# A change to a kernel

A Trainium2 kernel in raw Bass. Each change is traced through the code before it is run; then its result is given, and at the end why.

## The inputs

From the reference program:

~~~python
D_MODEL = 1024
BATCH = 1
SEQ = 512
DEPTH = 1
GM_WIDTH = D_MODEL // 2
GM_GROUPS = 8
GM_CHUNK = 128
DIL_PAIRS = ((128, 1), (512, 4), (2048, 16))
N_DIL = len(DIL_PAIRS)
HEADS_PER_GROUP = 8
HEAD_DIM = 64
ATT_WIDTH = HEADS_PER_GROUP * HEAD_DIM
N_ATT_HEADS = N_DIL * HEADS_PER_GROUP
ATT_BLOCK = 128
NEG_INF = -1e30
REL_BUCKETS = 32
REL_MAX_EXACT = 16
REL_MAX_DIST = 2048
N_EXPERTS = 32
TOP_K = 4
D_EXPERT = D_MODEL
SWIGLU_LIMIT = 7.0
SWIGLU_ALPHA = 1.702
MOE_BLOCK = 128
DN_ALPHA = (2 * DEPTH) ** 0.25
DN_BETA = (8 * DEPTH) ** -0.25
LN_EPS = 1e-5
UV_COLS = 2 * GM_WIDTH
QKV_COLS = N_DIL * 3 * ATT_WIDTH
GATE_COLS = 2 * D_MODEL
IN_COLS = UV_COLS + QKV_COLS + GATE_COLS
_first_inputs = first_inputs
_narrow_inputs = first_inputs
GRID_W = 64
CTX_LEN = 256
M_HEADS = 4
M_DH = 128
M_W = M_HEADS * M_DH
M_CHUNK = 128
CONV_W = 3
N_GATES = 4 * M_HEADS
A_HEADS = 8
A_KV = 2
A_REP = A_HEADS // A_KV
A_DH = 64
A_W = A_HEADS * A_DH
A_KVW = A_KV * A_DH
Q_BLOCK = 128
def setup_inputs(seed=0):
    out = dict(first_inputs(seed))
    for name, value in second_inputs(seed + 1).items():
        if name != "x":
            out[name + "_2"] = value
    return out
def setup_inputs(seed=0):
    import zlib
    import numpy as np
    out = dict(_drawn_inputs(seed))
    spreads = {}
    factors = {'conv_b_2': 64.0, 'mh_norm_w_2': 3.776}
    for name, (base, spread) in spreads.items():
        noise = np.random.default_rng([zlib.crc32(name.encode()), seed]).standard_normal(out[name].shape)
        drawn = base * np.exp(spread * noise) if base else spread * noise
        out[name] = __import__('jax').numpy.asarray(drawn.astype(out[name].dtype))
    for name, factor in factors.items():
        out[name] = (out[name] * factor).astype(out[name].dtype)
    return out
~~~

## The kernel

This version passes the check below. Parts that the changes do not touch are left out, as marked.

~~~python
from contextlib import ExitStack
import numpy as np
import concourse.bass as bass
from concourse import mybir
ALU = mybir.AluOpType
ACT = mybir.ActivationFunctionType
F32 = mybir.dt.float32
I32 = mybir.dt.int32
U32 = mybir.dt.uint32
AX_X = mybir.AxisListType.X
P = 128
T = 512
NT = T // P
D = 1024
KD = D // P
W = 512
HALVES = D // W
ALPHA = 2.0 ** 0.25
# ... lines 19 to 34 left out
MH, MD = 4, 128
PH, NK, PK = 8, 128, 16
PAIRS = PH * PK
NRING = 10
# ... lines 39 to 46 left out
def build(nc, A, K, out, dram):
    with ExitStack() as ctx:
# ... lines 49 to 52 left out
        mod = sb("mod", [P, 6 * D])
        x = sb("x", [P, NT, D])
        ps = ctx.enter_context(nc.psum_tensor("ps", [P, 8, W], F32))
# ... lines 56 to 58 left out
        with ExitStack() as early:
            wt = sb("wt", [P, NUNIT, 2, D], c=early)
            s_w = [nc.alloc_semaphore(f"e_w{u}") for u in range(NUNIT)]
# ... lines 62 to 68 left out
                hT = sb("hT", [P, KD, T], c=first)
# ... lines 70 to 76 left out
        mix = sb("mix", [P, NT, D])
        uv = sb("uv", [P, NRING, 2, D])
        with ExitStack() as second:
# ... lines 80 to 85 left out
            S = dict(ct=parts[0], va=parts[1].rearrange("p (t h c) -> p t h c", t=NA, h=MH), ko=parts[2],
# ... lines 87 to 96 left out
def first_mix(nc, A, K, dram, ident, tri, mod, x, ps, yT, hT, qkv, ring, mT, gB, s_wb):
# ... lines 98 to 117 left out
    with ExitStack() as ctx:
        def sb(name, shape, dt=F32):
            return ctx.enter_context(nc.sbuf_tensor(name, shape, dt))
        def sem(name):
            return take(nc, "f_" + name)
        with ExitStack() as ctx2:
# ... lines 124 to 170 left out
            s_part = sem("part")
# ... lines 172 to 187 left out
            s_hT = sem("hT")
# ... lines 189 to 199 left out
            s_sc = sem("sc")
# ... lines 201 to 234 left out
            with nc.Block() as block:
# ... lines 236 to 260 left out
                    def weights(n):
                        name = names[n]
                        if n >= NB:
                            sp.wait_ge(s_full, 4 * (n - NB + 1))
                        if name[:2] == "wa":
                            src = A["w_branch_a"].rearrange("(k p) n -> p k n", p=P)[:, :, int(name[2]) * W:(int(name[2]) + 1) * W]
                        else:
                            j = 11 + 2 * (name[1] == "b") + int(name[2]) if name[0] == "g" else n
                            src = A["w_in_units"][j].rearrange("p (k w) -> p k w", k=KD)
                        sp.dma_start(ring[:, n % NB, 0:src.shape[1]], src).then_inc(s_landed[n % NB], 16)
# ... lines 271 to 360 left out
                def _(pe):
# ... lines 362 to 393 left out
                    def project(m):
# ... lines 395 to 404 left out
                        for k in range(kt):
# ... lines 406 to 416 left out
                            else:
                                lhs, rhs = hT[:, k, j * P:(j + 1) * P], w
# ... lines 419 to 502 left out
                def _(act):
                    def root(n):
                        act.wait_ge(s_var, n)
                        act.activation(sd, sd, ACT.Sqrt).then_inc(s_sd, 1)
# ... lines 507 to 581 left out
                def _(dve):
                    count = [0]
                    def link(ins):
                        count[0] += 1
                        ins.then_inc(s_dve, 1)
                        dve.wait_ge(s_dve, count[0])
# ... lines 588 to 595 left out
                    def normalise(dst, src, t):
                        link(dve.tensor_scalar(dst, src, mv[:, t, 0:1], rstd[:, t:t + 1], ALU.subtract, ALU.mult))
# ... lines 598 to 748 left out
def first_merge(nc, A, K, dram, ident, tri, mod, x, ps, yT, hT, ring, mT, gB, blocks, pos, w4, wt, s_w, s_wb):
    PAD = 16
    with ExitStack() as ctx:
        def sb(name, shape, dt=F32):
            return ctx.enter_context(nc.sbuf_tensor("g_" + name, shape, dt))
        def sem(name):
            return take(nc, "g_" + name)
# ... lines 756 to 774 left out
        mv = small[:, 0:8].rearrange("p (t a) -> p t a", t=NT)
        st = small[:, 8:20].rearrange("p (a b) -> p a b", a=2)
        rstd = small[:, 20:24]
# ... lines 778 to 782 left out
        s_const, s_back, s_full, s_gate, s_branch, s_mix = (sem(n) for n in ("const", "back", "full", "gate", "branch", "mix"))
        s_dve, s_var, s_sd, s_h2, s_turn, s_h2T = (sem(n) for n in ("dve", "var", "sd", "h2", "turn", "h2T"))
        s_lg, s_ex, s_exp, s_mask, s_rank, s_pos, s_rows = (sem(n) for n in ("lg", "ex", "exp", "mask", "rank", "pos", "rows"))
        with nc.Block() as block:
# ... lines 787 to 867 left out
            def _(act):
                def root(n):
                    t = n // 2
                    act.wait_ge(s_var, n + 1)
                    act.activation(sd[:, t:t + 1], sd[:, t:t + 1], ACT.Sqrt).then_inc(s_sd, 1)
# ... lines 873 to 889 left out
            def _(dve):
                count = [0]
                def link(ins):
                    count[0] += 1
                    ins.then_inc(s_dve, 1)
                    dve.wait_ge(s_dve, count[0])
# ... lines 896 to 917 left out
                def choose(t):
                    dve.wait_ge(s_lg, t + 1)
                    link(dve.tensor_tensor(lg[:, t, :], ps[:, 2 * t, 0:NE], br[:, :], ALU.add))
                    link(dve.max(v8[:, t, :], lg[:, t, :]))
                    link(dve.max_index(i8[:, t, :], v8[:, t, :], lg[:, t, :]))
                    link(dve.tensor_copy(i8f[:, t, :], i8[:, t, :]))
                    link(dve.tensor_tensor(oh[:, t], iot[:, 0:NE].unsqueeze(1).broadcast_to([P, TOPK, NE]),
                                           i8f[:, t, 0:TOPK].unsqueeze(2).broadcast_to([P, TOPK, NE]), ALU.is_equal))
                    dve.tensor_reduce(mask[:, t, :], oh[:, t].rearrange("p k e -> p e k"), AX_X, ALU.add).then_inc(s_mask, 1)
# ... lines 927 to 972 left out
def experts(nc, A, K, dram, ident, ps, blocks, wt, s_w):
    with ExitStack() as ctx:
        def sb(name, shape, dt=F32):
            return ctx.enter_context(nc.sbuf_tensor("e_" + name, shape, dt))
        def sem(name):
            return take(nc, "e_" + name)
# ... lines 979 to 988 left out
        G, U, Y, XT, AT = range(5)
# ... lines 990 to 994 left out
        s_at, s_aT, s_y, s_out, s_dve, s_go = (sem(n) for n in ("at", "aTs", "y", "out", "dve", "go"))
# ... lines 996 to 998 left out
        with nc.Block() as block:
# ... lines 1000 to 1140 left out
            def _(dve):
                def body(i, first):
                    count = [0]
                    def link(ins):
                        count[0] += 1
                        ins.then_inc(s_dve, 1)
                        dve.wait_ge(s_dve, i * CHAIN + count[0])
# ... lines 1148 to 1173 left out
                def scaled(i):
                    dve.wait_ge(s_mm[11], i * 2 + 4)
                    dve.wait_ge(s_out, i * 32 + 32)
                    dve.tensor_tensor(yb[:, :], ps[:, Y, :], bias[:, 3, :], ALU.add).then_inc(s_y, 1)
# ... lines 1178 to 1187 left out
def second_project(nc, A, K, dram, ident, mod, x, ps, S, mix, pos, w4):
# ... lines 1189 to 1205 left out
    with ExitStack() as ctx:
        def sb(name, shape, dt=F32):
            return ctx.enter_context(nc.sbuf_tensor("p_" + name, shape, dt))
        def sem(name):
            return take(nc, "p_" + name)
        ring = sb("ring", [P, NSLOT, KD, W])
        hT = sb("hT", [P, KD, T])
# ... lines 1213 to 1223 left out
        mv = small[:, 0:8].rearrange("p (t a) -> p t a", t=NT)
        st = small[:, 8:20].rearrange("p (a b) -> p a b", a=2)
        rstd = small[:, 20:24]
# ... lines 1227 to 1231 left out
        s_h, s_ht, s_hT, s_full, s_free = sem("h"), sem("ht"), sem("hT"), sem("full"), sem("free")
        s_bg = sem("bg")
        s_dve, s_zp, s_conv, s_ct, s_kt, s_kc = sem("dve"), sem("zp"), sem("conv"), sem("ct"), sem("kt"), sem("kc")
        with nc.Block() as block:
            @block.sync
            def _(sp):
# ... lines 1238 to 1240 left out
                def weights(n):
                    (c0, width), slot = units[n]
                    sp.dma_start(ring[:, slot, :, 0:width], A["w_in_2"].rearrange("(k p) n -> p k n", p=P)[:, :, c0:c0 + width]
                                 ).then_inc(s_landed[slot], 16)
# ... lines 1245 to 1280 left out
            def _(pe):
# ... lines 1282 to 1291 left out
                def project(m):
                    n, kind, j, a = outputs[m]
                    (_, width), slot = units[n]
                    pe.wait_ge(s_landed[slot], 16 * seen[n])
                    if m >= NBANK:
                        pe.wait_ge(s_free, m - NBANK + 1)
                    for k in range(KD):
                        if kind == "z":
                            lhs = ring[:, slot, k, j * P:(j + 1) * P]
                            rhs = hTc[:, k, :] if a else hT[:, k, :]
                        else:
                            at = (hTc, j - NT) if j >= NT else (hT, j)
                            lhs, rhs = at[0][:, k, at[1] * P:(at[1] + 1) * P], ring[:, slot, k, 0:width]
                        last = nc.tensor.matmul(ps[:, m % NBANK, 0:rhs.shape[1]], lhs, rhs, start=(k == 0), stop=(k == KD - 1))
                    last.then_inc(s_full, 1)
# ... lines 1307 to 1334 left out
            def _(act):
                def scaled(t):
                    act.wait_ge(s_y[t], 16 * TOPK)
                    for k in range(TOPK):
                        last = act.activation(y[t % 2][:, k, :], y[t % 2][:, k, :], ACT.Copy, scale=w4[:, t, k:k + 1])
                    last.then_inc(s_sc, 1)
                def root(t):
                    act.wait_ge(s_var, t + 1)
                    act.activation(sd[:, t:t + 1], sd[:, t:t + 1], ACT.Sqrt).then_inc(s_sd, 1)
# ... lines 1344 to 1412 left out
            def _(dve):
                count = [0]
                def link(ins):
                    count[0] += 1
                    ins.then_inc(s_dve, 1)
                    dve.wait_ge(s_dve, count[0])
                def combined(t):
# ... lines 1420 to 1439 left out
                    dve.tensor_tensor(h[:, t % 2], h[:, t % 2], mod[:, 0:D], ALU.add).then_inc(s_h, 1)
                dve.wait_ge(s_modc, 16)
                dve.wait_ge(s_cx, 16)
                for i in range(NTC):
                    link(dve.tensor_tensor(h[:, i], h[:, i], modc[:, D:2 * D], ALU.mult))
                    dve.tensor_tensor(h[:, i], h[:, i], modc[:, 0:D], ALU.add).then_inc(s_h, 1)
# ... lines 1446 to 1460 left out
def second_heads(nc, A, K, dram, ident, tri, mod, ps, S, mix, s_wout):
    AHEADS, AKV, REP = 8, 2, 4
# ... lines 1463 to 1466 left out
    with ExitStack() as ctx:
        def sb(name, shape, dt=F32):
            return ctx.enter_context(nc.sbuf_tensor("h_" + name, shape, dt))
        def sem(name):
            return take(nc, "h_" + name)
        ct = S["ct"].rearrange("p (f t) -> p f t", f=8)
        zr, va, kt, om = S["zr"], S["va"], S["kt"], S["om"]
# ... lines 1474 to 1492 left out
        mh = sb("mh", [P, MH * MD])
        st = sb("st", [P, NT, MH, 6])
        mv = sb("mv", [P, NT * MH, 2])
        rs = sb("rs", [P, NT * MH])
        hm = mix[:, :, 0:MH * MD]
# ... lines 1498 to 1504 left out
        qT = sb("qT", [P, REP, T])
        kT = sb("kT", [P, TA])
        kw = qT[:, :, :].rearrange("p r t -> p (r t)").rearrange("p (b u s) -> p b u s", b=2, u=8)
# ... lines 1508 to 1515 left out
        s_cum, s_aa, s_ab, s_ar, s_ek, s_xk, s_eq, s_xq, s_wsc = (sem(n) for n in (
            "cum", "aa", "ab", "ar", "ek", "xk", "eq", "xq", "wsc"))
# ... lines 1518 to 1524 stand in the diff
        def logs(c):
# ... lines 1526 to 1529 left out
        def three(base, b):
            n = min(3, 8 - 3 * b)
            return slice(3 * b, 3 * b + n), ps[:, base + b, 0:n * (MD + 1)].rearrange("p (u c) -> p u c", u=n)
        def both(n):
# ... lines 1534 to 1536 left out
        with nc.Block() as block:
            @block.sync
            def _(sp):
                sp.dma_start(negm[:, :, :], K["negm"]).then_inc(s_load, 16)
                sp.dma_start(mh[:, :], A["mh_norm_w_2"].unsqueeze(0).broadcast_to([P, MH * MD])).then_inc(s_load, 16)
# ... lines 1542 to 1545 left out
                for u in range(2):
                    sp.dma_start(S["flat"][:, u * KD * W:(u + 1) * KD * W], A["w_out_2_units"][u]).then_inc(s_wout[u], 16)
            @block.gpsimd
            def _(pool):
                count = [0]
                def link(ins):
                    count[0] += 1
                    ins.then_inc(s_pool, 1)
                    pool.wait_ge(s_pool, count[0])
# ... lines 1555 to 1564 left out
                for t in range(NT):
                    for grp in range(3):
# ... lines 1567 to 1571 left out
                        for j, (z, w) in enumerate(((0, cos), (1, sin), (0, sin), (1, cos))):
                            last = pool.tensor_tensor(rt[:, j, 0:n], v[:, z], w, ALU.mult)
                        link(last)
# ... lines 1575 to 1580 stand in the diff
                    if i >= 2:
                        pe.wait_ge(s_ar, i - 1)
# ... lines 1583 to 1586 left out
                def products(i):
                    for d, hh in units():
                        t = steps[i][d]
                        last = nc.tensor.matmul(ps[:, d, hh * P:(hh + 1) * P], ct[:, hh, t * P:(t + 1) * P],
                                                ct[:, MH + hh, t * P:(t + 1) * P], start=True, stop=True)
# ... lines 1592 to 1636 left out
                pe.wait_ge(s_qk, 1)
# ... lines 1638 to 1642 left out
                last.then_inc(s_tq, 1)
                pe.wait_ge(s_qT, 1)
# ... lines 1645 to 1685 left out
            def _(act):
# ... lines 1687 to 1734 left out
                def exponentials(n):
                    act.wait_ge(s_am, n + 1)
                    if n >= 2:
                        act.wait_ge(s_at, n - 1)
                        act.wait_ge(s_rd, n - 1)
                    for g in range(AKV):
                        last = act.activation(pr[:, n % 2, g, :], both(n)[:, g * TA:(g + 1) * TA], ACT.Exp, scale=DH ** -0.5,
                                              bias=mxq[:, n % 2, g:g + 1], accum_out=dn[:, n % 2, g:g + 1])
                    last.then_inc(s_ae, 1)
# ... lines 1744 to 1756 left out
            def _(dve):
                count = [0]
                def link(ins):
                    count[0] += 1
                    ins.then_inc(s_dve, 1)
                    dve.wait_ge(s_dve, count[0])
# ... lines 1763 to 1840 left out
                dve.tensor_scalar(wsc[:, :, :], eq[:, 0], MD ** -0.5, None, ALU.mult).then_inc(s_wsc, 1)
                def decayed(c):
# ... lines 1843 to 1845 left out
                    dve.scalar_tensor_tensor(at, ps[:, 0:2, :], MD ** -0.5, at, ALU.mult, ALU.mult).then_inc(s_s, 1)
# ... lines 1847 to 1887 left out
                dve.tensor_scalar(rs[:, :], mv[:, :, 1], LN_EPS, None, ALU.add).then_inc(s_var, 1)
# ... lines 1889 to 1895 left out
                def denominators(n):
# ... lines 1897 to 1899 left out
                    dve.reciprocal(rd[:, n % 2, :], dn[:, n % 2, :]).then_inc(s_rd, 1)
                def outputs(t):
                    dve.wait_ge(s_ao, 2 * REP * (t + 1))
                    dve.tensor_copy(mix[:, t, MH * MD:], ps[:, 6 + t % 2, :]).then_inc(s_av, 1)
# ... lines 1904 to 1906 left out
                for n in range(PAIRS2):
# ... lines 1908 to 1910 left out
                    dve.tensor_copy(pT[:, n % 2].rearrange("p j q -> p (j q)"), both(n)).then_inc(s_aT, 1)
                    if n + 1 < PAIRS2:
                        denominators(n + 1)
                    if n + 2 < PAIRS2:
# ... lines 1915 to 1927 stand in the diff
NUNIT = 12
FIRST = NBLK + 1
ORDER = (0, 2, 1, 3)
def route_peer(nc, A, K, dram, ident, tri, mod, x, ps, mix, out, uv, s_wout):
    BATCH = PK
    NBATCH = NT * PH
    NR, ND, G = NRING, 8, 4
    TOTAL = NBATCH * BATCH
    HW = 2 * NK
    KEYS, WOUT = 5, 6
    SHIFT = NR - WOUT
    with ExitStack() as ctx:
        def sb(name, shape, dt=F32):
            return ctx.enter_context(nc.sbuf_tensor("q_" + name, shape, dt))
        def sem(name):
            return take(nc, "q_" + name)
        hT = sb("hT", [P, KD, T])
        wq = sb("wq", [P, 2, KD, HW])
        keysT = sb("keysT", [P, 2 * PH, NK])
        qT = sb("qT", [P, 2, T])
        sc = sb("sc", [P, 2, NT, 2, NK])
        ysum = sb("ysum", [P, 2, D])
# ... lines 1950 to 1969 left out
        wout = uv[:, 0:SHIFT].rearrange("p n a d -> p (n a d)").rearrange("p (u k w) -> p u k w", u=2, k=KD)
        ln1 = ysum
        tmp = mod[:, 0:D].rearrange("p (b c) -> p b c", b=2)
        junk = mod[:, 0:2 * D].rearrange("p (a d) -> p a d", a=2)
        fin = mod[:, 2 * D:3 * D]
# ... lines 1975 to 1977 left out
        mv = small[:, 0:8].rearrange("p (t a) -> p t a", t=NT)
        st = small[:, 8:20].rearrange("p (a b) -> p a b", a=2)
        rstd = small[:, 20:24]
        sd = small[:, 24:28]
        s_keys, s_ln1, s_ln2, s_tm, s_tT, s_kt, s_kT = (sem(n) for n in ("keys", "ln1", "ln2", "tm", "tT", "kt", "kT"))
        s_wq = [sem(f"wq{u}") for u in range(2)]
        s_full, s_mix, s_h, s_q, s_qe, s_sc, s_se = (sem(n) for n in ("full", "mix", "h", "q", "qe", "sc", "se"))
        s_u, s_v, s_ge, s_w, s_dg, s_f0, s_ev = (sem(n) for n in ("u", "v", "ge", "w", "dg", "f0", "ev"))
# ... lines 1986 to 1991 stand in the diff
            return (tri if n % ND < ND // 2 else spare)[:, n % (ND // 2), :]
        def tile_of(k):
            return ORDER[k % NT]
# ... lines 1995 to 2000 left out
        last_head = NT * (PH - 1)
        with nc.Block() as block:
            @block.sync
            def _(sp):
                sp.dma_start(keys, A["peer_keys_2"].rearrange("h a k d -> k (h a) d")).then_inc(s_keys, 16)
                for h in range(2):
                    sp.dma_start(wq[:, h].rearrange("p k w -> p (k w)"), A["peer_wq_2_units"][h]).then_inc(s_wq[h], 16)
                sp.dma_start(ln1[:, 0, :], A["ln1_g_2"].unsqueeze(0).broadcast_to([P, D])).then_inc(s_ln1, 16)
                sp.dma_start(ln1[:, 1, :], A["ln1_b_2"].unsqueeze(0).broadcast_to([P, D])).then_inc(s_ln1, 16)
                sp.dma_start(iot[:, :], K["iota"].unsqueeze(0)[:, 0:PK].broadcast_to([P, PK])).then_inc(s_iot, 16)
                for h in range(2, PH):
                    sp.wait_ge(s_q, NT if h == 2 else q_done(h - 2, 1))
                    sp.dma_start(wq[:, h % 2].rearrange("p k w -> p (k w)"), A["peer_wq_2_units"][h]).then_inc(s_wq[h % 2], 16)
                    if h == 2:
                        sp.wait_ge(s_h, NT)
                        sp.dma_start(ln2[:, 0, :], A["ln2_g_2"].unsqueeze(0).broadcast_to([P, D])).then_inc(s_ln2, 16)
                        sp.dma_start(ln2[:, 1, :], A["ln2_b_2"].unsqueeze(0).broadcast_to([P, D])).then_inc(s_ln2, 16)
                for i in range(NT):
                    sp.wait_ge(s_fin, i + 1)
                    sp.dma_start(out.rearrange("(t p) d -> t p d", p=P)[ORDER[i]], x[:, ORDER[i], :]).then_inc(s_out, 16)
# ... lines 2021 to 2033 stand in the diff
                                            in_=A["peer_uv"],
                                            in_offset=bass.IndirectOffsetOnAxis(ap=picks[:, n:n + 1], axis=0)
# ... lines 2036 to 2072 stand in the diff
                    pe.wait_ge(s_wq[h % 2], 16 * (h // 2 + 1))
                    pe.wait_ge(s_se, scores_done(h - 1))
                    for k in range(KD):
                        last = nc.tensor.matmul(ps[:, 6 + c, :], wq[:, h % 2, k, c * NK:(c + 1) * NK], hT[:, k, :],
                                                start=(k == 0), stop=(k == KD - 1))
                    last.then_inc(s_q, 1)
                def scores(h):
                    pe.wait_ge(s_qe, q_done(h, 1))
                    for i, t in enumerate(ORDER):
                        for c in range(2):
                            last = nc.tensor.matmul(ps[:, 6 + i // 2, (2 * (i % 2) + c) * NK:(2 * (i % 2) + c + 1) * NK],
                                                    qT[:, c, t * P:(t + 1) * P], keysT[:, 2 * h + c, :], start=True, stop=True)
                    last.then_inc(s_sc, 1)
                for i in range(NT):
                    for k in range(4):
# ... lines 2088 to 2108 stand in the diff
                    if j == 0 and t >= 2 and k >= 2:
                        pe.wait_ge(s_ev, k // 2)
                    fresh = j == 0 and (h == 0 or t >= 2)
                    closing = j == BATCH - 1 and (h == PH - 1 or t >= 2)
                    pe.wait_ge(s_uv[n % NR], 16 * (n // NR + 1))
                    pe.wait_ge(s_dg, n + 1)
                    for c in range(2):
# ... lines 2116 to 2126 stand in the diff
                def keep(m):
# ... lines 2128 to 2134 stand in the diff
                    act.wait_ge(s_var, i + 1)
                    act.activation(sd[:, t:t + 1], sd[:, t:t + 1], ACT.Sqrt).then_inc(s_sd, 1)
                def first_queries(i):
                    t = ORDER[i]
# ... lines 2139 to 2147 stand in the diff
                    act.copy(qT[:, c, :], ps[:, 6 + c, :]).then_inc(s_qe, 1)
                def scores(h):
# ... lines 2150 to 2152 left out
                    act.copy(sc[:, h % 2].rearrange("p (a i) c k -> p a (i c k)", a=2), ps[:, 6:8, :]).then_inc(s_se, 1)
                def exponentials(k):
                    act.wait_ge(s_g, k + 1)
                    act.activation(gt[:, k % 4, :], gt[:, k % 4, :], ACT.Exp, accum_out=gs[:, k % 4:k % 4 + 1]).then_inc(s_ex, 1)
                for m in range(NT):
                    keep(m)
                act.wait_ge(s_kt, 1)
# ... lines 2160 to 2194 stand in the diff
                root(2 * NT - 1)
            @block.vector
            def _(dve):
# ... lines 2198 to 2204 left out
                        dve.wait_ge(s_link, done[0])
                def link(ins):
# ... lines 2207 to 2217 stand in the diff
                    for a in range(2):
                        last = dve.bn_stats(st[:, a, :], x[:, t, a * W:(a + 1) * W])
# ... lines 2220 to 2234 stand in the diff
                    if part == 0:
                        dve.wait_ge(s_se, k + 1 if k < NT else scores_done(k // NT))
                        for c in range(2):
                            mark(dve.max(v16[:, c, 0:8], lists[c]))
                    elif part == 1:
                        for c in range(2):
                            mark(dve.max_index(i16[:, c, 0:8], v16[:, c, 0:8], lists[c]))
                    elif part == 2:
# ... lines 2243 to 2262 left out
                    elif part == 9:
                        mark(dve.max_index(p16[:, 8:16], t16[:, 8:16], cand2))
                        if k >= 4:
                            dve.wait_ge(s_w, (k - 3) * (BATCH // G))
                        dve.tensor_tensor(gt[:, k % 4, :], t16[:, :], t16[:, 0:1].broadcast_to([P, PK]), ALU.subtract).then_inc(s_g, 1)
# ... lines 2268 to 2278 left out
                    elif part == 14:
                        mark(dve.tensor_reduce(ijf[:, :, :], oneh[:, :, :, :], AX_X, ALU.add))
                    else:
                        mark(dve.scalar_tensor_tensor(ijf[:, 0, :], ijf[:, 0, :], float(NK), ijf[:, 1, :], ALU.mult, ALU.add))
                        settle()
                        dve.tensor_copy(picks[:, k * BATCH:(k + 1) * BATCH], ijf[:, 0, :]).then_inc(s_r, 1)
                        dve.wait_ge(s_r, k + 1)
                        dve.wait_ge(s_g, k + 1)
                def dot(n):
                    k, j = n // BATCH, n % BATCH
# ... lines 2289 to 2294 stand in the diff
                                             ALU.mult, ALU.mult, accum_out=ap[:, k % 2, j:j + 1]).then_inc(s_u, 1)
                def weights(k, g):
                    a = k % 2
                    if g == 0:
                        if k >= 2:
                            dve.wait_ge(s_dg, BATCH * (k - 1))
# ... lines 2301 to 2307 stand in the diff
                def gather_sum(k):
                    t = tile_of(k)
                    at = ysum[:, t - 2, :].rearrange("p (c d) -> p c d", c=2)
                    dve.wait_ge(s_v, BATCH * (k + 1))
                    if k < NT:
                        dve.tensor_copy(at, acc(t)).then_inc(s_ev, 1)
# ... lines 2314 to 2323 stand in the diff
                            gather_sum(k)
                            dve.wait_ge(s_ev, k // 2 + 1)
                            total = ysum[:, t - 2, :].rearrange("p (c d) -> p c d", c=2)
# ... lines 2327 to 2333 stand in the diff
                    elif step == 3:
                        link(dve.bn_aggr(mv[:, t, :], st.rearrange("p a b -> p (a b)")))
                    elif step == 4:
                        dve.tensor_scalar(sd[:, t:t + 1], mv[:, t, 1:2], LN_EPS, None, ALU.add).then_inc(s_var, 1)
                        if k == last_head:
                            dve.wait_ge(s_ln2, 32)
                        link(dve.scalar_tensor_tensor(x[:, t, :], x[:, t, :], mv[:, t, 0:1], ln2[:, 0, :], ALU.subtract, ALU.mult))
                    elif step == 5:
# ... lines 2342 to 2371 stand in the diff
def constants():
    i = np.arange(P)
    ident = np.eye(P, dtype=np.float32)
    before = (i[:, None] < i[None, :]).astype(np.float32)
# ... lines 2376 to 2379 left out
    for g, r in enumerate(DIL):
# ... lines 2381 to 2433 left out
~~~

## The check

Each version is built for the chip and then run in the instruction-level simulator with its race detector on. The run must end, and the outputs must be finite and agree with the reference within bounds. A version can fail by a data race, a semaphore race, a deadlock, NaN or inf, wrong values, a read of memory that it has not written, or a refusal by the build. The simulator fills memory that was never written with NaN and refuses most reads of bytes that still belong to an earlier tile.

## Change 1, to the kernel above

~~~diff
--- before.py
+++ after.py
@@ -1518,7 +1518,7 @@
         s_d, s_sc, s_s, s_st, s_sT, s_nm, s_ns, s_na, s_kw, s_kv, s_C, s_fin = (sem(n) for n in (
             "d", "sc", "s", "st", "sTs", "nm", "ns", "na", "kw", "kv", "C", "fin"))
         s_var, s_sd, s_sq, s_rq, s_rr, s_pool = (sem(n) for n in ("var", "sd", "sq", "rq", "rr", "pool"))
-        s_qk, s_tq, s_qT = sem("qk"), sem("tq"), sem("qTs")
+        s_qk, s_tq, s_qT, s_rs = sem("qk"), sem("tq"), sem("qTs"), sem("rs")
         s_as, s_am, s_ae, s_rd, s_ap, s_at, s_aT, s_ao, s_av = (sem(n) for n in ("as", "am", "ae", "rd", "ap", "at", "aTs", "ao", "av"))
         def units():
             return [(d, hh) for d in range(2) for hh in range(MH)]
@@ -1575,6 +1575,14 @@
                         pool.tensor_tensor(o[:, 0], rt[:, 0, 0:n], rt[:, 1, 0:n], ALU.subtract)
                         link(pool.tensor_tensor(o[:, 1], rt[:, 2, 0:n], rt[:, 3, 0:n], ALU.add))
                 pool.sem_inc(s_qk, 1)
+                pool.wait_ge(s_rs, 1)
+                for t in range(NT):
+                    at = hm[:, t, :].rearrange("p (h c) -> p h c", h=MH)
+                    four = slice(t * MH, (t + 1) * MH)
+                    link(pool.tensor_tensor(at, at, mv[:, four, 0:1].broadcast_to([P, MH, MD]), ALU.subtract))
+                    link(pool.tensor_tensor(at, at, rs[:, four].unsqueeze(2).broadcast_to([P, MH, MD]), ALU.mult))
+                    link(pool.tensor_tensor(hm[:, t, :], hm[:, t, :], mh[:, :], ALU.mult))
+                    link(pool.tensor_tensor(hm[:, t, :], hm[:, t, :], om[:, t, :], ALU.mult))
             @block.tensor
             def _(pe):
                 def spreads(i):
@@ -1915,13 +1923,7 @@
                         maximum(n + 2)
                     if n == 3:
                         dve.wait_ge(s_sd, 2)
-                        link(dve.reciprocal(rs[:, :], rs[:, :]))
-                    if 4 <= n < 12:
-                        for u in (2 * (n - 4), 2 * (n - 4) + 1):
-                            at = hm[:, u // MH, (u % MH) * MD:(u % MH + 1) * MD]
-                            link(dve.tensor_scalar(at, at, mv[:, u, 0:1], rs[:, u:u + 1], ALU.subtract, ALU.mult))
-                            link(dve.tensor_tensor(at, at, mh[:, (u % MH) * MD:(u % MH + 1) * MD], ALU.mult))
-                            link(dve.tensor_tensor(at, at, om[:, u // MH, (u % MH) * MD:(u % MH + 1) * MD], ALU.mult))
+                        dve.reciprocal(rs[:, :], rs[:, :]).then_inc(s_rs, 1)
                     if n % REP == 1 and n > REP:
                         outputs(n // REP - 1)
                 outputs(NT - 1)
@@ -1986,6 +1988,14 @@
         s_uv = [sem(f"uv{i}") for i in range(NR)]
         s_dve, s_var, s_sd, s_fin, s_out = (sem(n) for n in ("dve", "var", "sd", "fin", "out"))
         s_iot, s_link, s_g, s_ex, s_gr, s_r = (sem(n) for n in ("iota", "link", "g", "ex", "gr", "r"))
+        s_aff = sem("aff")
+        def bank(i):
+            return 6 if i == 0 else 2
+        FIRST_AFTER = {(0, 3): 1, (0, 11): 2, (1, 7): 3}
+        def groups(k):
+            if k < NBATCH - 1:
+                return [(G * g, G) for g in range(BATCH // G)]
+            return [(G * g, G) for g in range(BATCH // G - 1)] + [(BATCH - G + g, 1) for g in range(G)]
         def slot(n):
             return (n + SHIFT) % NR
         def dg(n):
@@ -2021,13 +2031,19 @@
                 sp.wait_ge(s_out, 16 * NT)
             @block.gpsimd
             def _(pool):
+                gain, shift, both = mod[:, 4 * D:5 * D], mod[:, 3 * D:4 * D], mod[:, D:2 * D]
+                pool.wait_ge(s_ln1, 32)
+                pool.tensor_tensor(both, ln1[:, 1, :], gain, ALU.mult).then_inc(s_aff, 1)
+                pool.wait_ge(s_aff, 1)
+                pool.tensor_tensor(gain, gain, ln1[:, 0, :], ALU.mult).then_inc(s_aff, 1)
+                pool.tensor_tensor(shift, shift, both, ALU.add).then_inc(s_aff, 1)
                 for n in range(TOTAL):
                     if n % BATCH == 0:
                         pool.wait_ge(s_r, n // BATCH + 1)
                     if n == KEYS:
                         pool.wait_ge(s_kt, 1)
-                    if n == WOUT:
-                        pool.wait_ge(s_full, 2 * NT)
+                    if n in (WOUT, WOUT + 2):
+                        pool.wait_ge(s_full, 2 * NT - 2 if n == WOUT else 2 * NT)
                     if n >= NR:
                         pool.wait_ge(s_v, n - NR + 1)
                     pool.indirect_dma_start(out=uv[:, slot(n), :, :].rearrange("p a d -> p (a d)"), out_offset=None,
@@ -2036,37 +2052,34 @@
                                             ).then_inc(s_uv[n % NR], 16)
             @block.tensor
             def _(pe):
-                def project(i):
+                def project(i, u):
                     t = ORDER[i]
-                    for u in range(2):
-                        pe.wait_ge(s_wout[u], 16)
-                        for k in range(KD):
-                            lhs = hT[:, k, t * P:(t + 1) * P] if k < 4 else mix[:, t, k * P:(k + 1) * P]
-                            last = nc.tensor.matmul(ps[:, 2 * i + u, :], lhs, wout[:, u, k, :], start=(k == 0), stop=(k == KD - 1))
-                        last.then_inc(s_full, 1)
+                    pe.wait_ge(s_wout[u], 16)
+                    for k in range(KD):
+                        lhs = hT[:, k, t * P:(t + 1) * P] if k < 4 else mix[:, t, k * P:(k + 1) * P]
+                        last = nc.tensor.matmul(ps[:, 2 * i + u, :], lhs, wout[:, u, k, :], start=(k == 0), stop=(k == KD - 1))
+                    last.then_inc(s_full, 1)
                 def first_queries(i):
                     t = ORDER[i]
                     pe.wait_ge(s_h, i + 1)
                     if i >= 1:
                         pe.wait_ge(s_se, i)
-                    if i == NT - 1:
-                        pe.wait_ge(s_mix, 2 * NT)
                     for b in range(2):
                         for k in range(4):
-                            last = nc.tensor.transpose(ps[:, 6 + b, k * P:(k + 1) * P],
+                            last = nc.tensor.transpose(ps[:, bank(i) + b, k * P:(k + 1) * P],
                                                        mix[:, t, (4 * b + k) * P:(4 * b + k + 1) * P], ident[:, :])
                         last.then_inc(s_tm, 1)
                     pe.wait_ge(s_tT, NT + 2 * i + 2)
                     pe.wait_ge(s_wq[0], 16)
                     for c in range(2):
                         for k in range(KD):
-                            last = nc.tensor.matmul(ps[:, 6, c * P:(c + 1) * P], wq[:, 0, k, c * NK:(c + 1) * NK],
+                            last = nc.tensor.matmul(ps[:, bank(i), c * P:(c + 1) * P], wq[:, 0, k, c * NK:(c + 1) * NK],
                                                     hT[:, k, t * P:(t + 1) * P], start=(k == 0), stop=(k == KD - 1))
                     last.then_inc(s_q, 1)
                     pe.wait_ge(s_qe, i + 1)
                     pe.wait_ge(s_kT, 1)
                     for c in range(2):
-                        last = nc.tensor.matmul(ps[:, 7, c * NK:(c + 1) * NK], qT[:, c, t * P:(t + 1) * P], keysT[:, c, :],
+                        last = nc.tensor.matmul(ps[:, bank(i) + 1, c * NK:(c + 1) * NK], qT[:, c, t * P:(t + 1) * P], keysT[:, c, :],
                                                 start=True, stop=True)
                     last.then_inc(s_sc, 1)
                 def queries(h, c):
@@ -2088,21 +2101,22 @@
                         last = nc.tensor.transpose(ps[:, i, k * P:(k + 1) * P], mix[:, ORDER[i], k * P:(k + 1) * P], ident[:, :])
                     last.then_inc(s_tm, 1)
                 pe.wait_ge(s_tT, 2)
-                project(0)
+                project(0, 0)
+                project(0, 1)
                 pe.wait_ge(s_keys, 16)
                 for c in range(2 * PH):
                     last = nc.tensor.transpose(ps[:, 4 + c // 4, (c % 4) * P:(c % 4 + 1) * P], keys[:, c, :], ident[:, :])
                 last.then_inc(s_kt, 1)
                 pe.wait_ge(s_tT, NT)
-                project(1)
+                project(1, 0)
                 pe.wait_ge(s_kT, 1)
                 first_queries(0)
-                project(2)
-                first_queries(1)
-                pe.wait_ge(s_se, 2)
-                project(3)
-                pe.wait_ge(s_mix, 2 * NT)
-                first_queries(2)
+                project(1, 1)
+                project(2, 0)
+                pe.wait_ge(s_se, 1)
+                project(3, 0)
+                project(2, 1)
+                project(3, 1)
                 for n in range(TOTAL):
                     k, j = n // BATCH, n % BATCH
                     h, t = k // NT, tile_of(k)
@@ -2116,11 +2130,14 @@
                         last = nc.tensor.matmul(acc(t)[:, c, :], dg(n), uv[:, slot(n), 1, c * W:(c + 1) * W],
                                                 start=fresh, stop=closing)
                     last.then_inc(s_v, 1)
-                    if k == 0 and j == 3:
-                        first_queries(3)
-                    if h + 1 < PH and k % NT == 0 and j in (7, 13):
-                        queries(h + 1, int(j == 13))
-                    if h + 1 < PH and k % NT == 1 and j == 5:
+                    if (k, j) in FIRST_AFTER:
+                        first_queries(FIRST_AFTER[k, j])
+                    if (k, j) == (1, BATCH - 1):
+                        pe.wait_ge(s_se, NT)
+                    for c in range(2):
+                        if h + 1 < PH and (k % NT, j) == (((1, 12), (2, 0)) if h == 0 else ((0, 7), (0, 13)))[c]:
+                            queries(h + 1, c)
+                    if h + 1 < PH and (k % NT, j) == ((2, 2) if h == 0 else (1, 5)):
                         scores(h + 1)
             @block.scalar
             def _(act):
@@ -2128,7 +2145,7 @@
                     i, b = (m, 0) if m < NT else ((m - NT) // 2, m % 2)
                     t = ORDER[i]
                     act.wait_ge(s_tm, m + 1)
-                    src = ps[:, m if m < NT else 6 + b, :]
+                    src = ps[:, m if m < NT else bank(i) + b, :]
                     act.copy(hT[:, 4 * b:4 * b + 4, t * P:(t + 1) * P], src.rearrange("p (k q) -> p k q", k=4)).then_inc(s_tT, 1)
                 def root(i):
                     t = ORDER[i % NT]
@@ -2139,9 +2156,9 @@
                     keep(NT + 2 * i)
                     keep(NT + 2 * i + 1)
                     act.wait_ge(s_q, i + 1)
-                    act.copy(qT[:, :, t * P:(t + 1) * P], ps[:, 6, 0:2 * P].rearrange("p (c q) -> p c q", c=2)).then_inc(s_qe, 1)
+                    act.copy(qT[:, :, t * P:(t + 1) * P], ps[:, bank(i), 0:2 * P].rearrange("p (c q) -> p c q", c=2)).then_inc(s_qe, 1)
                     act.wait_ge(s_sc, i + 1)
-                    act.copy(sc[:, 0, i].rearrange("p c k -> p (c k)"), ps[:, 7, 0:2 * NK]).then_inc(s_se, 1)
+                    act.copy(sc[:, 0, i].rearrange("p c k -> p (c k)"), ps[:, bank(i) + 1, 0:2 * NK]).then_inc(s_se, 1)
                 def queries(h, c):
                     act.wait_ge(s_q, q_done(h, c))
                     act.wait_ge(s_sc, scores_done(h - 1))
@@ -2160,35 +2177,41 @@
                 act.copy(keysT[:, :, :].rearrange("p (a b) k -> p a (b k)", a=4), ps[:, 4:8, :]).then_inc(s_kT, 1)
                 root(0)
                 first_queries(0)
+                exponentials(0)
                 root(1)
-                first_queries(1)
-                exponentials(0)
-                root(2)
-                root(3)
-                first_queries(2)
-                exponentials(1)
                 for k in range(NBATCH):
                     h = k // NT
-                    for g in range(BATCH // G):
-                        at = ap[:, k % 2, G * g:G * g + G]
-                        act.wait_ge(s_u, BATCH * k + G * (g + 1))
+                    if k == 1:
+                        root(3)
+                    for g, (j0, size) in enumerate(groups(k)):
+                        at = ap[:, k % 2, j0:j0 + size]
+                        act.wait_ge(s_u, BATCH * k + j0 + size)
                         act.activation(at, at, ACT.Gelu).then_inc(s_ge, 1)
                         act.wait_ge(s_w, k * (BATCH // G) + g + 1)
-                        for j in range(G * g, G * g + G):
+                        for j in range(j0, j0 + size):
                             n = k * BATCH + j
                             if n >= ND:
                                 act.wait_ge(s_v, n - ND + 1)
                             act.activation(dg(n), ident[:, :], ACT.Copy, scale=w[:, k % 2, j:j + 1]).then_inc(s_dg, 1)
-                        if k == 0 and g == 1:
+                        if (k, g) == (0, 0):
+                            root(2)
+                        if (k, g) == (0, 1):
+                            first_queries(1)
+                        if (k, g) == (0, 2):
+                            exponentials(1)
+                            first_queries(2)
+                        if (k, g) == (1, 0):
+                            exponentials(2)
+                        if (k, g) == (1, 1):
                             first_queries(3)
                         if h + 1 < PH:
-                            if k % NT == 0 and g == 3:
+                            if (k % NT, g) == ((1, 3) if h == 0 else (0, 3)):
                                 queries(h + 1, 0)
-                            if k % NT == 1 and g == 0:
+                            if (k % NT, g) == ((2, 0) if h == 0 else (1, 0)):
                                 queries(h + 1, 1)
-                            if k % NT == 1 and g == 2:
+                            if (k % NT, g) == ((2, 0) if h == 0 else (1, 2)):
                                 scores(h + 1)
-                    if k + 2 < NBATCH:
+                    if 1 <= k < NBATCH - 2:
                         exponentials(k + 2)
                     if k > last_head:
                         root(NT + k - 1 - last_head)
@@ -2207,11 +2230,13 @@
                     count[0] += 1
                     ins.then_inc(s_dve, 1)
                     dve.wait_ge(s_dve, count[0])
-                def normalise(i):
+                def residual(i, dots):
                     t = ORDER[i]
+                    if dots:
+                        dve.wait_ge(s_u, dots)
                     for hf in range(2):
                         at = x[:, t, hf * W:(hf + 1) * W]
-                        dve.wait_ge(s_full, 2 * i + hf + 1)
+                        dve.wait_ge(s_full, 2 * i + hf + 1 if i < 2 else 2 * hf + i + 3)
                         link(dve.tensor_tensor(tmp[:, hf], ps[:, 2 * i + hf, :], mod[:, 2 * D + hf * W:2 * D + (hf + 1) * W], ALU.mult))
                         dve.scalar_tensor_tensor(at, at, ALPHA, tmp[:, hf], ALU.mult, ALU.add).then_inc(s_mix, 1)
                     dve.wait_ge(s_mix, 2 * i + 2)
@@ -2220,15 +2245,20 @@
                     link(last)
                     link(dve.bn_aggr(mv[:, t, :], st.rearrange("p a b -> p (a b)")))
                     dve.tensor_scalar(sd[:, t:t + 1], mv[:, t, 1:2], LN_EPS, None, ALU.add).then_inc(s_var, 1)
+                def modulated(i):
+                    t = ORDER[i]
                     if i == 0:
-                        dve.wait_ge(s_ln1, 32)
+                        dve.wait_ge(s_aff, 3)
                         dve.wait_ge(s_tm, NT)
-                    link(dve.scalar_tensor_tensor(x[:, t, :], x[:, t, :], mv[:, t, 0:1], ln1[:, 0, :], ALU.subtract, ALU.mult))
+                    link(dve.scalar_tensor_tensor(mix[:, t, :], x[:, t, :], mv[:, t, 0:1], mod[:, 4 * D:5 * D], ALU.subtract, ALU.mult))
                     dve.wait_ge(s_sd, i + 1)
                     link(dve.reciprocal(rstd[:, t:t + 1], sd[:, t:t + 1]))
+                    dve.scalar_tensor_tensor(mix[:, t, :], mix[:, t, :], rstd[:, t:t + 1], mod[:, 3 * D:4 * D],
+                                             ALU.mult, ALU.add).then_inc(s_h, 1)
+                def scaled(i):
+                    t = ORDER[i]
+                    link(dve.scalar_tensor_tensor(x[:, t, :], x[:, t, :], mv[:, t, 0:1], ln1[:, 0, :], ALU.subtract, ALU.mult))
                     link(dve.scalar_tensor_tensor(x[:, t, :], x[:, t, :], rstd[:, t:t + 1], ln1[:, 1, :], ALU.mult, ALU.add))
-                    link(dve.tensor_tensor(mix[:, t, :], x[:, t, :], mod[:, 4 * D:5 * D], ALU.mult))
-                    dve.tensor_tensor(mix[:, t, :], mix[:, t, :], mod[:, 3 * D:4 * D], ALU.add).then_inc(s_h, 1)
                 def choose(k, part):
                     lists = [sc[:, (k // NT) % 2, k % NT, c, :] for c in range(2)]
                     settle()
@@ -2289,6 +2319,8 @@
                     dve.wait_ge(s_uv[n % NR], 16 * (n // NR + 1))
                     if n >= 2:
                         dve.wait_ge(s_u, n - 1)
+                    if j == 0 and k < NT:
+                        dve.wait_ge(s_h, k + 1)
                     if j == 0 and k >= 2:
                         dve.wait_ge(s_w, (k - 1) * (BATCH // G))
                     dve.scalar_tensor_tensor(junk[:, n % 2, :], uv[:, slot(n), 0, :], 1.0, mix[:, tile_of(k), :],
@@ -2301,7 +2333,8 @@
                         dve.wait_ge(s_ex, k + 1)
                         dve.reciprocal(gr[:, a:a + 1], gs[:, k % 4:k % 4 + 1]).then_inc(s_gr, 1)
                         dve.wait_ge(s_gr, k + 1)
-                    four = slice(G * g, G * g + G)
+                    j0, size = groups(k)[g]
+                    four = slice(j0, j0 + size)
                     dve.wait_ge(s_ge, k * (BATCH // G) + g + 1)
                     dve.scalar_tensor_tensor(w[:, a, four], ap[:, a, four], gr[:, a:a + 1], gt[:, k % 4, four],
                                              ALU.mult, ALU.mult).then_inc(s_w, 1)
@@ -2314,10 +2347,15 @@
                     else:
                         dve.wait_ge(s_ev, k // 2)
                         dve.tensor_tensor(at, acc(t), at, ALU.add).then_inc(s_ev, 1)
+                def earlier_heads():
+                    t = ORDER[-1]
+                    dve.wait_ge(s_ev, (NBATCH - 1) // 2)
+                    link(dve.tensor_tensor(fin, ysum[:, t - 2, :], mod[:, 5 * D:], ALU.mult))
+                    link(dve.scalar_tensor_tensor(x[:, t, :], x[:, t, :], ALPHA, fin, ALU.mult, ALU.add))
                 def finish(k, step):
                     t, i = tile_of(k), NT + k - last_head
                     if step == 0:
-                        if t < 2:
+                        if t < 2 or k == NBATCH - 1:
                             dve.wait_ge(s_v, BATCH * (k + 1))
                             total = acc(t)
                         else:
@@ -2327,7 +2365,7 @@
                         link(dve.tensor_tensor(fin.rearrange("p (c d) -> p c d", c=2), total,
                                                mod[:, 5 * D:].rearrange("p (c d) -> p c d", c=2), ALU.mult))
                     elif step == 1:
-                        link(dve.scalar_tensor_tensor(x[:, t, :], x[:, t, :], ALPHA, fin, ALU.mult, ALU.add))
+                        link(dve.scalar_tensor_tensor(x[:, t, :], x[:, t, :], ALPHA if k < NBATCH - 1 else 1.0, fin, ALU.mult, ALU.add))
                     elif step == 2:
                         for a in range(2):
                             link(dve.bn_stats(st[:, a, :], x[:, t, a * W:(a + 1) * W]))
@@ -2342,30 +2380,49 @@
                         dve.wait_ge(s_sd, i + 1)
                         link(dve.reciprocal(rstd[:, t:t + 1], sd[:, t:t + 1]))
                         dve.scalar_tensor_tensor(x[:, t, :], x[:, t, :], rstd[:, t:t + 1], ln2[:, 1, :], ALU.mult, ALU.add).then_inc(s_fin, 1)
-                normalise(0)
-                normalise(1)
+                RESIDUAL = ((), (), (0, 5), (1, 0))
+                MODULATED = ((), (), (0, 8), (1, 1))
+                SCALED = ((0, 0), (0, 2), (0, 9), (1, 10))
+                CHOICE = {1: {(0, 11): range(0, 6), (0, 12): range(6, 11), (0, 13): range(11, 16)},
+                          2: {(1, 2 + a): range(2 * a, 2 * a + 2) for a in range(8)},
+                          3: {**{(1, 11 + a): range(2 * a, 2 * a + 2) for a in range(5)}, **{(2, a): range(10 + a, 11 + a) for a in range(6)}},
+                          4: {(2, 6 + a): ((0, 1), (2,), (3, 4), (5,), (6, 7), (8,), (9, 10), (11, 12), (13, 14), (15,))[a] for a in range(10)}}
+                def opening(k, j):
+                    if k < 2:
+                        for i in range(NT):
+                            if (k, j) == RESIDUAL[i]:
+                                residual(i, BATCH * k + j + 1)
+                            if (k, j) == MODULATED[i]:
+                                modulated(i)
+                            if (k, j) == SCALED[i]:
+                                scaled(i)
+                    for c in range(1, NT + 1):
+                        for part in CHOICE[c].get((k, j), ()):
+                            choose(c, part)
+                residual(0, 0)
+                modulated(0)
                 dve.wait_ge(s_iot, 16)
                 for part in range(16):
                     choose(0, part)
-                normalise(2)
-                for part in range(16):
-                    choose(1, part)
-                normalise(3)
-                dve.wait_ge(s_mix, 2 * NT)
-                dve.wait_ge(s_h, NT)
+                residual(1, 0)
+                modulated(1)
                 for k in range(NBATCH):
                     for j in range(BATCH):
                         dot(k * BATCH + j)
-                        if k + 2 < NBATCH:
+                        if k > 2 and k + 2 < NBATCH:
                             choose(k + 2, j)
-                        if j % G == G - 1:
-                            weights(k, j // G)
+                        if (j + 1) in [j0 + size for j0, size in groups(k)]:
+                            weights(k, [j0 + size for j0, size in groups(k)].index(j + 1))
+                        if k <= 2:
+                            opening(k, j)
                         if j == 8 and 1 <= k <= last_head and tile_of(k - 1) >= 2:
                             gather_sum(k - 1)
                         if k > last_head and j in (6, 8, 10, 12, 14):
                             finish(k - 1, (j - 6) // 2)
                         if k > last_head + 1 and j == 4:
                             finish(k - 2, 5)
+                        if k == NBATCH - 1 and j == 2:
+                            earlier_heads()
                 finish(NBATCH - 2, 5)
                 for step in range(6):
                     finish(NBATCH - 1, step)
~~~

### Trace

**1. Hunks in order.**
- `second_heads`: new semaphore `s_rs`. The Pool engine takes over normalising `hm` (`mix[:, :, 0:512]`), reading `mv`, `rs`, `mh`, `om`. DVE keeps only the reciprocal of `rs`.
- `route_peer`: new `s_aff`, `bank(i)` (6 for i=0, else 2), `FIRST_AFTER`, and `groups(k)`, which splits the last four of batch 31 into singles.
- Pool folds the ln1 affine into `mod[3D:5D]`, with `both` = `mod[D:2D]`. The gather into the `wout` slots gets a split wait.
- PE: `project(i, u)` is reordered, first queries use banks 2,3, and queries/scores of head 1 move.
- ACT: roots, first queries and exponentials move into the batch loop.
- DVE: `normalise` becomes `residual`, `modulated`, `scaled`, placed by tables; `earlier_heads` and a changed `finish` follow.

**2. Pool in `second_heads`.** `mv[:, four, 0:1]` is [P,4,1] broadcast to [P,4,128]; `rs[:, four].unsqueeze(2)` likewise. All operands are SBUF, so Pool may touch them. Is `hm` complete? `s_rs` follows DVE's statistics (`s_var`, then `s_sd` 2), so DVE's earlier work on `hm` and `mv` precedes it. Every new Pool op is linked through `s_pool`; the Trainium skill says consecutive Pool instructions are no barrier between Q7 cores, and these waits supply one. DVE's `outputs` writes columns 512 onward, which are disjoint. The wait for `mh` lies in left-out lines; the old DVE code read it with no printed wait, so DVE's ordering must come from there, and `s_rs` passes on whatever precedes the reciprocal. `s_qk` is signalled before the `s_rs` wait, so no cycle arises.

**3. The affine fold.** Old: ((x−m)·r·g+b)·gain+shift. New: (x−m)·(gain·g)·r+(shift+b·gain). These are equal. The second Pool op overwrites `gain` after `s_aff` 1, so the first has read it. DVE waits `s_aff` 3, the total. `both` lies under `junk[:, 1]`, whose first write, dot 1, comes after that wait.

**4. `project` and the gather.** The completion order is (0,0)1, (0,1)2, (1,0)3, (1,1)4, (2,0)5, (3,0)6, (2,1)7, (3,1)8. `residual` waits: i=1 → 3,4; i=2 → `2*hf+5` = 5,7; i=3 → 6,8. All match. `slot(6)=0`, `slot(8)=2`; unit 0 of `wout` is 4096 floats, slots 0 and 1, unit 1 is slots 2 and 3. Gather 6 waits 6, when all u=0 products are done; gather 8 waits 8. The order agrees with the skipped wait at n=7.

**5. PSUM banks.** `project(3,0)` writes bank 6 after `s_se` 1, when ACT has drained first query 0 from banks 6 and 7. First query 1 writes banks 2,3 after `s_h` 2, which follows `residual(1)`'s reads; query 2 has `s_se` 2, query 3 has `s_se` 3. `acc` is in left-out lines; queries hold 6 and 7, and batch 2 (t=1) may use 2,3, before which `pe.wait_ge(s_se, NT)` stands at (1,15). Suppose t≥2 accumulates in 4,5: n=16 needs `s_dg` 17, hence DVE's `weights(1,0)`, which follows `residual(2)` at (0,5). Head 1 queries write bank 6 at (1,12), after first query 3 waited `s_h` 4, hence after `residual(3)` read banks 6,7.

**6. Deadlock, batch 0.** ACT at (0,0) gives dg 0–3, then `root(2)` waits `s_var` 3. DVE reaches `residual(2)` at (0,5), needing only `s_ge` 1 and `s_full` 7, so it proceeds. `modulated(2)` at (0,8) then finds `s_sd` 3. PE runs query 1 after n=3; ACT serves it after dg 4–7, which need no `s_v`. At (0,2) ACT writes dg 8–11 on `s_v` 1–4, then `exponentials(1)` waits `s_g` 2. DVE raises that at (0,12), with `choose(1)` needing `s_se` 2. Dot 12 needs gather 12, on `s_v` 3. Query 2 on PE follows n=11 and has dg 12. No cycle.

**7. Deadlock, batches 1 and 2.** `root(3)` needs DVE's (1,0): dot 16 needs gather 16, `s_r` 2 from (0,13), and `s_v` 7. `modulated(3)` at (1,1) then completes. `exponentials(2)` at ACT (1,0) waits `s_g` 3, part 9 of `choose(2)` at (1,6); DVE first blocks on later ACT work at j=7. Query 3 at ACT (1,1) meets PE (1,7). `choose(3)` starts at (1,11), `s_se` 4. ACT's `queries(1,0)` at (1,3) follows dg 28–31, and PE issues it after n=28. At (2,0) ACT does `queries(1,1)` and `scores(1)` after dg 32–35; PE needs only n=32 and n=34. `choose(4)` starts at (2,6). No cycle.

**8. Shared DVE scratch.** Does `tmp` (`mod[0:D]`) collide with `junk[:, 0]`? `residual(2)` waits `s_u` 6 at (0,5) and `residual(3)` waits `s_u` 17 at (1,0), covering every issued dot; both then wait `s_mix` before another dot. Choices never overlap: 1 ends at (0,13), 2 runs (1,2)–(1,9), 3 runs (1,11)–(2,5), 4 starts at (2,6). `ln1` is `ysum`; its last read is `scaled(3)` at (1,10), while `gather_sum(1)` writes at (2,8). The x operations are linked, and `dot` gained `s_h` k+1 for k<4. `ln2`'s destination is left out; its load still waits `s_h` 4, after all reads of the gain and shift.

**9. The tail.** Batch 31 has seven groups: `s_ge` and `s_w` end at 124+7 = 131. The single at j=12 waits `s_u` 509, which dot 508 has raised; ACT and DVE agree on the index. `exponentials` covers 0,1,2, then 3 to 31. `earlier_heads` waits `s_ev` 15: `gather_sum` of odd batches 1–27 gives 14, and `finish(29)` at batch 30 gives 15. It uses `fin` at (31,2), after `finish(29)` consumed it and before `finish(30)` starts at j=6. ALPHA is applied once and the last step uses 1.0 with `acc(3)`, waited by `s_v` 512. The total matches the old sum.

**10. Weighing.** The riskiest new accesses are first queries in banks 2,3 beside accumulation, closed by `s_h`, `s_se` and the wait at (1,15), and `tmp` over `junk`, closed by `dve.wait_ge(s_u, dots)`. What remains open sits in left-out lines: `acc`, `ln2`, the `mh` load wait. No printed line yields a fault, so a pass is forecast.

Verdict before the run: it passes the check (chance of passing: 80 in 100).

### Result

The version passed the check. It also gave the right result on a Trainium2 chip.

## Why change 1 passed

A near version failed with a data race:

~~~text
RaceCondition: Single-core race (core 0)
WRITE(mod) without proper synchronization with prior op WRITE(mod) which is DVE instruction #1493, but this WRITE is only synchronized with DVE instructions through #1491.
Prior Instruction I-13562 : DVE TensorScalarPtr wait:S[q_u]>=3 out=[dt.float32@mod_set:[[6144, 128], [1, 1024]], dt.float32@q_ap_set+4:[[32, 128], [1, 1]]] in=[dt.float32@uv_set+16384:[[20480, 128], [1, 1024]], 1, dt.float32@mix_set:[[4096, 128], [1, 1024]]] op0=AluOpType.mult reverse0=False op1=AluOpType.mult reverse1=False apply_transpose=False is_tensor_scalar_addr=False is_scalar_tensor_tensor=True is_tensor_tensor_scan=False negate_second_output=False  update:S[q_u]++1
[cut]
~~~

From that version to this one:

~~~diff
--- before.py
+++ after.py
@@ -2136,7 +2136,7 @@
                         pe.wait_ge(s_se, NT)
                     for c in range(2):
-                        if h + 1 < PH and (k % NT, j) == ((1, 12), (2, 0))[c]:
+                        if h + 1 < PH and (k % NT, j) == (((1, 12), (2, 0)) if h == 0 else ((0, 7), (0, 13)))[c]:
                             queries(h + 1, c)
-                    if h + 1 < PH and (k % NT, j) == (2, 2):
+                    if h + 1 < PH and (k % NT, j) == ((2, 2) if h == 0 else (1, 5)):
                         scores(h + 1)
             @block.scalar
@@ -2201,13 +2201,16 @@
                             exponentials(1)
                             first_queries(2)
+                        if (k, g) == (1, 0):
+                            exponentials(2)
                         if (k, g) == (1, 1):
                             first_queries(3)
                         if h + 1 < PH:
-                            if (k % NT, g) == (1, 3):
+                            if (k % NT, g) == ((1, 3) if h == 0 else (0, 3)):
                                 queries(h + 1, 0)
-                            if (k % NT, g) == (2, 0):
+                            if (k % NT, g) == ((2, 0) if h == 0 else (1, 0)):
                                 queries(h + 1, 1)
+                            if (k % NT, g) == ((2, 0) if h == 0 else (1, 2)):
                                 scores(h + 1)
-                    if k + 2 < NBATCH:
+                    if 1 <= k < NBATCH - 2:
                         exponentials(k + 2)
                     if k > last_head:
@@ -2228,6 +2231,8 @@
                     ins.then_inc(s_dve, 1)
                     dve.wait_ge(s_dve, count[0])
-                def residual(i):
+                def residual(i, dots):
                     t = ORDER[i]
+                    if dots:
+                        dve.wait_ge(s_u, dots)
                     for hf in range(2):
                         at = x[:, t, hf * W:(hf + 1) * W]
@@ -2387,5 +2392,5 @@
                         for i in range(NT):
                             if (k, j) == RESIDUAL[i]:
-                                residual(i)
+                                residual(i, BATCH * k + j + 1)
                             if (k, j) == MODULATED[i]:
                                 modulated(i)
@@ -2395,10 +2400,10 @@
                         for part in CHOICE[c].get((k, j), ()):
                             choose(c, part)
-                residual(0)
+                residual(0, 0)
                 modulated(0)
                 dve.wait_ge(s_iot, 16)
                 for part in range(16):
                     choose(0, part)
-                residual(1)
+                residual(1, 0)
                 modulated(1)
                 for k in range(NBATCH):
~~~

The place most easily broken is the scratch in `mod`. `tmp = mod[:, 0:D]` is the same 1024 floats as `junk[:, 0]`, which every even dot writes. `residual(2)` now runs between dots, at (0, 5).

Dot n waits only for `s_u` n−1. After dot 5 the DVE has therefore waited for `s_u` 4, which covers dots 0 to 3. Dot 4, the last writer of `junk[:, 0]`, is not covered.

The near version's message shows this write. Its prior op waits `S[q_u]>=3`, writes `mod_set` at offset 0 over 1024 elements and `q_ap_set+4`, which matches dot 4. The blamed later write is likely the first `tmp` write of `residual(2)`, since the message does not print it.

The passing version adds `dve.wait_ge(s_u, dots)` with `BATCH * k + j + 1`, giving 6 at (0, 5) and 17 at (1, 0). That covers every dot issued.

The deciding rule is the message's: program order on DVE does not synchronise two writes. The Trainium skill's Vector page measures stale reads after writes on one engine, not this write after write; the near version was not run on a chip.

Moving `exponentials(2)` to ACT (1, 0) also matters. At the end of batch 0 it would wait `s_g` 3, raised at (1, 6), while `weights(1, 0)` at (1, 3) waits for ACT's `s_ge` 5. The near version still had that placement, but its message reports only the race, so the deadlock is inferred from the code and not shown by a run.

The trace in hindsight. The forecast was right. Step 8 decided it: 6 and 17 are the right `s_u` values and cover all issued dots. Step 7 rightly placed `exponentials(2)` before DVE's block at j=7.

Step 6 is false in "needing only s_ge 1 and s_full 7". Before `residual(2)` gets through, `weights(0, 0)` also waits `s_ex` 1, the dots wait on `s_uv`, and the residual waits `s_u` 6 and `s_mix` 6. These are met, so its conclusion stands.

Step 5 rested on a guess about `acc`, and step 2 on an unseen wait for `mh`. The pass shows that neither gave a fault in this run.

To carry over. When work is moved between instructions of a loop on the same engine, check whether its scratch aliases the loop's output and whether a wait covers the most recent such write, since each dot here waits only for the dot two before it.
